# A change to a kernel

A Trainium2 kernel in raw Bass. Each change is traced through the code before it is run; then its result is given, and at the end why.

## The inputs

From the reference program:

~~~python
D_MODEL = 2048
BATCH = 1
SEQ = 256
DEPTH = 2
CHUNK = 64
Q_BLOCK = 128
ROPE_THETA = 10000.0
EPS = 1e-6
NEG = -1e30
D_MIX = D_MODEL
D_FF = 4 * D_MODEL
A_HEADS = 4
A_DQK = D_MIX // 16
A_DV = 2 * A_DQK
A_WIDTH = A_HEADS * A_DV
B_GROUPS = 4
B_CH = D_MIX // 16
B_WIDTH = B_GROUPS * B_CH
B_BLOCK = 128
C_HEADS = 4
C_DH = D_MIX // 16
C_WIDTH = C_HEADS * C_DH
IDX_HEADS = 8
IDX_DH = D_MIX // 32
TOPK_MAX = 256
IN_SIZES = (
    A_HEADS * 2 * A_DQK,
    A_HEADS * 2 * A_DQK,
    A_HEADS * A_DV,
    B_WIDTH,
    B_WIDTH,
    C_WIDTH,
    C_WIDTH,
    C_WIDTH,
    IDX_HEADS * IDX_DH,
    IDX_DH,
    IDX_HEADS,
)
N_IN = sum(IN_SIZES)
kernel_name = "hybrid_diffattn_gmlp_dsa_trunk"
_drawn_inputs = setup_inputs
def setup_inputs(seed: int = 0) -> dict:
    key = jax.random.key(seed)
    ks = jax.random.split(key, 17)
    def nrm(k, shape, s):
        return jax.random.normal(k, shape, jnp.float32) * s
    L = DEPTH
    return {
        "x": nrm(ks[0], (BATCH, SEQ, D_MODEL), 1.0),
        "c": nrm(ks[1], (BATCH, D_MODEL), 1.0),
        "w_mod": nrm(ks[2], (L, D_MODEL, 6 * D_MODEL), 0.5 * D_MODEL ** -0.5),
        "b_mod": nrm(ks[3], (L, 6 * D_MODEL), 0.01),
        "w_in": nrm(ks[4], (L, D_MODEL, N_IN), D_MODEL ** -0.5),
        "w_out": nrm(ks[5], (L, D_MIX, D_MODEL), D_MIX ** -0.5),
        "a_qnorm": 1.0 + nrm(ks[6], (L, A_DQK), 0.05),
        "a_knorm": 1.0 + nrm(ks[7], (L, A_DQK), 0.05),
        "a_lambda": nrm(ks[8], (L, 4, A_DQK), 0.1),
        "a_subln": 1.0 + nrm(ks[9], (L, A_DV), 0.05),
        "b_vnorm": 1.0 + nrm(ks[10], (L, B_WIDTH), 0.05),
        "b_ws": nrm(ks[11], (L, B_GROUPS, B_BLOCK, B_BLOCK), B_BLOCK ** -0.5),
        "b_bias": 1.0 + nrm(ks[12], (L, B_GROUPS, B_BLOCK), 0.1),
        "c_qnorm": 1.0 + nrm(ks[13], (L, C_DH), 0.05),
        "c_knorm": 1.0 + nrm(ks[14], (L, C_DH), 0.05),
        "w_ff1": nrm(ks[15], (L, D_MODEL, D_FF), D_MODEL ** -0.5),
        "w_ff2": nrm(ks[16], (L, D_FF, D_MODEL), D_FF ** -0.5),
    }
def setup_inputs(seed=0):
    import zlib
    import numpy as np
    out = dict(_drawn_inputs(seed))
    spreads = {}
    factors = {'a_qnorm': 8.0,
     'a_knorm': 8.0,
     'a_subln': 4.952,
     'b_vnorm': 8.0,
     'b_bias': 3.747,
     'c_qnorm': 8.0,
     'c_knorm': 8.0}
    for name, (base, spread) in spreads.items():
        noise = np.random.default_rng([zlib.crc32(name.encode()), seed]).standard_normal(out[name].shape)
        drawn = base * np.exp(spread * noise) if base else spread * noise
        out[name] = __import__('jax').numpy.asarray(drawn.astype(out[name].dtype))
    for name, factor in factors.items():
        out[name] = (out[name] * factor).astype(out[name].dtype)
    return out
~~~

## The kernel

This version passes the check below. Parts that the changes do not touch are left out, as marked.

~~~python
import math
from contextlib import ExitStack
import numpy as np
import concourse.bass as bass
from concourse import mybir
F32 = mybir.dt.float32
F32R = mybir.dt.float32r
I32 = mybir.dt.int32
ACT = mybir.ActivationFunctionType
ALU = mybir.AluOpType
AX = mybir.AxisListType
P = 128
D = 2048
S = 256
T = S // P
KT = D // P
DEPTH = 2
D_FF = 4 * D
CHUNK = 64
EPS = 1e-6
NEG = -1e30
TAKEN = -3e38
TOPK = S // 4
DH = 128
IDX_HEADS, IDX_DH = 8, 64
N = 512
UNIT_KT = 2
UNITS = KT // UNIT_KT
RAW_SLOTS, SPLIT_SLOTS, MOD_SLOTS = 4, 2, 4
MODW = 1024
HALF_TILES = KT
QK_SCALE = DH ** -0.5
IDX_SCALE = IDX_HEADS ** -0.5 * IDX_DH ** -0.5
GELU_A, GELU_B = 0.044715, math.sqrt(2.0 / math.pi)
IN_CHUNKS = {
# ... lines 36 to 39 left out
IN_NAMES = list(IN_CHUNKS)
N_IN_CHUNKS = len(IN_NAMES)
N_OUT_CHUNKS = D // N
UP = D // N
ROUNDS = D_FF // D
IN_UNITS = N_IN_CHUNKS * UNITS
STRAIGHT_UNITS = IN_UNITS + N_OUT_CHUNKS * UNITS
ROUND_UNITS = 2 * UP * UNITS
LAYER_UNITS = STRAIGHT_UNITS + ROUNDS * ROUND_UNITS
LAYER_CHUNKS = LAYER_UNITS // UNITS
LAYER_ACT_CHUNKS = N_IN_CHUNKS + ROUNDS * UP
LAYER_DVE_CHUNKS = N_OUT_CHUNKS + ROUNDS * UP
# ... lines 52 to 62 left out
OUT_UNITS = _out_units()
SH1, SC1, G1, SH2, SC2, G2 = range(6)
def mod_plan(l):
    params = [G1, SH2, SC2, G2] if l == 0 else [SC2, G2]
    return [(p, h, UNITS + (2 * i + h) * HALF_TILES) for i, p in enumerate(params) for h in (0, 1)]
ROUND_PARAMS = [SH1, SC1, G1, SH2]
HALVES_BEFORE = [4, 4 + len(mod_plan(0)) + 2 * ROUNDS]
ROPED = ["ck", "cq", "ak0", "aq0", "ak1", "aq1"]
def evac_at(name):
    return IN_NAMES.index(name) * UNITS + UNITS + 1
GROUPS = {"C": 46, "A0": 67, "A1": 91}
def _steps():
# ... lines 75 to 103 left out
    pe += [("z_B", 106), ("T_xB", 110)]
    pe += [("gb_0", 44), ("gb_1", 45)]
    dve += [("g_0", 46), ("g_1", 47)]
    return [[x for x in sorted(s, key=lambda x: x[1])] for s in (pe, act, dve)]
PE_SIDE, ACT_SIDE, DVE_SIDE = _steps()
def build_trunk(nc, x, c, w_mod, b_mod, w_in, w_out, a_qnorm, a_knorm, a_lambda, a_subln, b_vnorm,
                b_ws, b_bias, c_qnorm, c_knorm, w_ff1, w_ff2, rope, out):
    ctx = ExitStack()
    def sb(name, shape, dt=F32):
        return ctx.enter_context(nc.sbuf_tensor(name, shape, dt))
    def ps(name, shape):
        return ctx.enter_context(nc.psum_tensor(name, shape, F32))
    def sem(name):
        return ctx.enter_context(nc.semaphore(name))
    with ctx:
        x_sb = sb("x_sb", [P, T, D])
# ... lines 120 to 126 left out
        raw_mod = sb("raw_mod", [P, MOD_SLOTS, MODW])
        mod_acc = sb("mod_acc", [P, 2, MODW])
        gate = sb("gate", [P, D])
        stage = sb("stage", [P, 4, T * N])
        keys = sb("keys", [P, 4, S])
        queries = sb("queries", [P, 4, S])
        values = sb("values", [P, T, N])
        scores = sb("scores", [P, 4, S])
        probs_t = sb("probs_t", [P, 8, P])
        mask = sb("mask", [P, T, S])
        idx_keys = sb("idx_keys", [P, 2, S])
        square = sb("square", [P, N])
        ident = sb("ident", [P, P])
        ones = sb("ones", [P, 1])
        rope_sb = sb("rope_sb", [P, T, 2 * DH + 2 * IDX_DH])
# ... lines 142 to 145 left out
        qk_gain = sb("qk_gain", [P, 4, DH])
        sub_gain = sb("sub_gain", [P, 2 * DH])
        v_gain = sb("v_gain", [P, N])
        ws_raw = sb("ws_raw", [P, 4, P])
        ws_t = sb("ws_t", [P, 4, P])
        bias_raw = sb("bias_raw", [4, P])
        bias_t = sb("bias_t", [P, 4])
# ... lines 153 to 173 left out
        main = [ps(f"main{i}", [P, T, N]) for i in range(2)]
        aux = [ps(f"aux{i}", [P, T * N]) for i in range(2)]
        raw_loaded = [sem(f"raw_loaded{i}") for i in range(RAW_SLOTS)]
        hi_ready, lo_ready, unit_used = sem("hi_ready"), sem("lo_ready"), sem("unit_used")
        mod_loaded = [sem(f"mod_loaded{i}") for i in range(MOD_SLOTS)]
        mod_used, mod_reduced, mod_ready = sem("mod_used"), sem("mod_reduced"), sem("mod_ready")
        main_free_act, main_free_dve = sem("main_free_act"), sem("main_free_dve")
# ... lines 181 to 189 left out
        gated, x_ready = sem("gated"), sem("x_ready")
# ... lines 191 to 196 left out
        def step_value(steps, name):
            return [s for s, _ in steps].index(name) + 1
        def after_pe(eng, l, name):
            eng.wait_ge(pe_step[l], step_value(PE_SIDE, name))
        def after_act(eng, l, name):
            eng.wait_ge(act_step[l], step_value(ACT_SIDE, name))
        def after_dve(eng, l, name):
            eng.wait_ge(dve_step[l], step_value(DVE_SIDE, name))
        def mod_halves(l):
            return {u0 + i: (HALVES_BEFORE[l] + n, p, h, i)
                    for n, (p, h, u0) in enumerate(mod_plan(l)) for i in range(HALF_TILES)}
        def round_tile_at(i):
            return 2 + (i * 15) // 8
        ROUND_TILES = {round_tile_at(i): i for i in range(2 * HALF_TILES)}
        aux_of = {}
        block = ctx.enter_context(nc.Block())
        @block.tensor
        def _(pe):
            held = [None, None]
            taken = [0]
            def take_aux(key, free):
                n = taken[0] % 2
                taken[0] += 1
# ... lines 220 to 224 left out
            def act_frees(l, name):
                return act_step[l], step_value(ACT_SIDE, name)
            def dve_frees(l, name):
                return dve_step[l], step_value(DVE_SIDE, name)
            def products(slot, left_hi, left_lo, kt0, first, last, bank, width=N):
                for s in range(UNIT_KT):
                    kt = kt0 + s
                    for t in range(T):
# ... lines 233 to 239 left out
                        ins = nc.tensor.matmul(acc, lo, w_hi[:, slot, s, 0:width], start=False, stop=end)
                ins.then_inc(unit_used, 1)
            def transposes(dst, src):
                for t in range(T):
                    blocks = src(t).rearrange("p (b c) -> p b c", c=P)
                    for b in range(blocks.shape[1]):
                        at = b * S + t * P
                        ins = nc.tensor.transpose(dst[:, at:at + P], blocks[:, b, :], ident[:])
                return ins
            def mod_reduce(half, param, h, done):
                l = 0 if half < HALVES_BEFORE[0] + len(mod_plan(0)) else 1
                dst = take_aux(("mod", half), (mod_ready, half + 1))
# ... lines 252 to 359 left out
            def norm(nn):
                for g in range(4):
                    dst = take_aux(("norm", nn, g), (norm_h, 4 * nn + g + 1))
                    pe.wait_ge(norm_x, 4 * nn + g + 1)
                    transposes(dst, lambda t: stage[:, g % 2, t * N:(t + 1) * N]).then_inc(norm_t, 1)
            def ff_round(l, q, base, k_end):
                r0 = l * ROUNDS * UP + UP * q
                for k in range(2, k_end):
                    n = base + k
                    up = k % ROUND_UNITS < UP * UNITS
                    j = k // UNITS
                    pe.wait_ge(lo_ready, n + 1)
                    if k % UNITS == 0:
                        c2 = j - 2
                        if j % 8 in (0, 1, 6, 7):
                            pe.wait_ge(main_free_dve, l * LAYER_DVE_CHUNKS + N_OUT_CHUNKS + UP * q
                                       + (j - 2 - UP if j >= 6 else j - 2) + 1)
                        else:
                            pe.wait_ge(main_free_act, l * LAYER_ACT_CHUNKS + N_IN_CHUNKS + UP * q + c2 + 1)
                    if not up and k % UNITS in (0, 2, 4, 6) and j == UP:
                        pe.wait_ge(hidden_lo, r0 + (k % UNITS) // 2 + 1)
                    left = (act_hi, act_lo) if up else (mid_hi, mid_lo)
                    products(k % SPLIT_SLOTS, left[0], left[1], UNIT_KT * (k % UNITS), k % UNITS == 0,
                             k % UNITS == UNITS - 1, (l * LAYER_CHUNKS + N_IN_CHUNKS + N_OUT_CHUNKS + j) % 2)
                    if k % UNITS == 1 and 1 <= j <= UP:
                        i = j - 1
                        if l == 0:
                            free = (mod_ready, round_half(q) - 1 + i) if i < 2 else (hidden_lo, r0 + i - 1)
                        else:
                            free = (hidden_lo, r0 + i - 1)
                        pe.wait_ge(*free)
                        pe.wait_ge(hidden_ready, r0 + i + 1)
                        transposes(aux[(aux0 + i) % 2],
                                   lambda t: stage[:, 0, t * N:(t + 1) * N]).then_inc(hidden_t, 1)
                    if l == 0 and k == 36:
                        round_reduce(q, 0, r0)
                    if l == 0 and k == 62:
                        round_reduce(q, 1, r0)
            def round_half(q):
                return HALVES_BEFORE[0] + len(mod_plan(0)) + 2 * q
            def round_reduce(q, h, r0):
                pe.wait_ge(hidden_lo, r0 + 3 + h)
                pe.wait_ge(mod_used, HALF_TILES * (round_half(q) + h + 1))
                dst, cols = aux[(aux0 + h) % 2], MODW // P
                nc.tensor.matmul(dst[:, 0:cols], b_mod_sb[:, 1, :],
                                 ident[0:96, bass.ds(q * KT + h * cols, cols)], start=True, stop=False)
                for j in range(cols):
                    ins = nc.tensor.matmul(dst[:, j:j + 1], mod_acc[:, h, j * P:(j + 1) * P], ones[:],
                                           start=False, stop=(j == cols - 1))
                ins.then_inc(mod_reduced, 1)
            def g1_halves(l):
                return HALVES_BEFORE[0] + 2 if l == 0 else HALVES_BEFORE[0] + len(mod_plan(0)) + 6
# ... lines 412 to 419 left out
            for l in range(DEPTH):
# ... lines 421 to 462 left out
                for k in (0, 1):
                    pe.wait_ge(lo_ready, base + k + 1)
                    if k == 0:
                        pe.wait_ge(norm_split, 4 * (2 * l + 1) + 1)
                        pe.wait_ge(main_free_dve, l * LAYER_DVE_CHUNKS + N_OUT_CHUNKS - 1)
                    products(k, act_hi, act_lo, UNIT_KT * k, k == 0, False,
                             (l * LAYER_CHUNKS + N_IN_CHUNKS + N_OUT_CHUNKS) % 2)
                for i in (0, 1):
                    dst = take_aux(("gb2", l, i), (gate2_ready, 2 * l + i + 1))
                    if i == 0:
                        pe.wait_ge(mod_ready, HALVES_BEFORE[l] + len(mod_plan(l)))
                    gate_rows(G2, i, dst).then_inc(gate_sum, 1)
                pe.wait_ge(norm_split, 4 * (2 * l + 2))
# ... lines 476 to 486 left out
        def _(act):
            links = [0]
            def link(ins):
                links[0] += 1
                ins.then_inc(act_link, 1)
                act.wait_ge(act_link, links[0])
            def round_hi(n, n_over_slots, slot, half, width=N):
                act.wait_ge(raw_loaded[slot], 16 * (n_over_slots + 1))
                if not isinstance(n, int) or n >= SPLIT_SLOTS:
                    act.wait_ge(unit_used, n - 1)
                nc.scalar.activation(w_hi[:, half, :, 0:width], raw_w[:, slot, :, 0:width],
                                     ACT.Copy).then_inc(hi_ready, 1)
            def hi(n):
                k = n % LAYER_UNITS
                width = IN_CHUNKS[IN_NAMES[k // UNITS]][1] if k < IN_UNITS else N
                round_hi(n, n // RAW_SLOTS, n % RAW_SLOTS, n % SPLIT_SLOTS, width)
            def side(l, name):
# ... lines 504 to 507 left out
                if kind == "ev":
                    c = IN_NAMES.index(what)
                    bank, width = main[(l * LAYER_CHUNKS + c) % 2], IN_CHUNKS[what][1]
                    act.wait_ge(unit_used, l * LAYER_UNITS + UNITS * (c + 1))
                    if what in ("cv", "av0", "av1"):
                        if what != "cv":
                            after_pe(act, l, {"av0": "oC1", "av1": "oA01"}[what])
                        nc.scalar.activation(values[:], bank[:], ACT.Copy).then_inc(main_free_act, 1)
                        act.wait_ge(main_free_act, l * LAYER_ACT_CHUNKS + c + 1)
                        act.sem_inc(done, 1)
# ... lines 518 to 599 left out
            def norm(nn, x_count):
                l, second = divmod(nn, 2)
                if x_count:
                    act.wait_ge(x_ready, x_count)
                else:
                    act.wait_ge(x_loaded, 16 * T)
                    act.wait_ge(lam_dots, 1)
                for t in range(T):
                    junk = stage[:, 2 * t:2 * t + 2, :].rearrange("p a b -> p (a b)")
                    ins = nc.scalar.activation(junk, x_sb[:, t, :], ACT.Square, accum_out=row_ss[:, t:t + 1])
                ins.then_inc(norm_ss, 1)
                act.wait_ge(norm_r, nn + 1)
                shift = SH2 if second else SH1
                def rows(g):
                    if g >= 2:
                        act.wait_ge(norm_t, 4 * nn + g - 1)
                    for t in range(T):
                        ins = nc.scalar.activation(stage[:, g % 2, t * N:(t + 1) * N],
                                                   x_sb[:, t, g * N:(g + 1) * N], ACT.Copy,
                                                   scale=row_r[:, t:t + 1])
                    ins.then_inc(norm_x, 1)
                def modulate(g):
                    act.wait_ge(norm_t, 4 * nn + g + 1)
                    if g >= 2:
                        act.wait_ge(norm_split, 4 * nn + g - 1)
                    src = aux[aux_of["norm", nn, g]]
                    for j in range(4):
                        kt = 4 * g + j
                        ins = nc.scalar.activation(stage[:, 2 + g % 2, j * S:(j + 1) * S],
                                                   src[:, j * S:(j + 1) * S], ACT.Identity,
                                                   bias=mod_col[:, shift, kt:kt + 1],
                                                   scale=scale_col[:, kt:kt + 1])
                    ins.then_inc(norm_h, 1)
                rows(0)
                rows(1)
                modulate(0)
                rows(2)
                modulate(1)
                rows(3)
                modulate(2)
                modulate(3)
            def ff_round(l, q, base, k_end):
                r0 = l * ROUNDS * UP + UP * q
                for k in range(2, k_end):
                    round_hi(base + k, (l * LAYER_UNITS + STRAIGHT_UNITS) // RAW_SLOTS
                             + (ROUND_UNITS // RAW_SLOTS) * q + k // RAW_SLOTS,
                             k % RAW_SLOTS, k % SPLIT_SLOTS)
                    j, u = divmod(k, UNITS)
                    if u == 1 and 1 <= j <= UP:
                        i = j - 1
                        bank = main[(l * LAYER_CHUNKS + N_IN_CHUNKS + N_OUT_CHUNKS + i) % 2]
                        act.wait_ge(unit_used, base + UNITS * j)
                        nc.scalar.activation(stage[:, 0, :], bank[:].rearrange("p t n -> p (t n)"),
                                             ACT.Relu).then_inc(main_free_act, 1)
                        act.wait_ge(main_free_act,
                                    l * LAYER_ACT_CHUNKS + N_IN_CHUNKS + UP * q + i + 1)
                        nc.scalar.activation(stage[:, 0, :], stage[:, 0, :],
                                             ACT.Square).then_inc(hidden_ready, 1)
                    if u == 3 and 1 <= j <= UP:
                        i = j - 1
                        act.wait_ge(hidden_t, r0 + i + 1)
                        nc.scalar.activation(mid_hi[:, 4 * i:4 * i + 4, :].rearrange("p a b -> p (a b)"),
                                             aux[(aux_of["rounds", l] + i) % 2][:],
                                             ACT.Copy).then_inc(hidden_hi, 1)
# ... lines 664 to 674 left out
            nc.scalar.activation(lam[:], lam[:], ACT.Exp).then_inc(lam_exp, 1)
            for l in range(DEPTH):
                first = l * LAYER_UNITS
                hi(first)
                hi(first + 1)
                norm(2 * l, l * LAYER_DVE_CHUNKS)
                steps = list(ACT_SIDE)
                for k in range(2, STRAIGHT_UNITS + 2):
                    hi(first + k)
                    while steps and steps[0][1] <= k:
                        side(l, steps.pop(0)[0])
                assert not steps
                norm(2 * l + 1, l * LAYER_DVE_CHUNKS + N_OUT_CHUNKS)
                base = first + STRAIGHT_UNITS
                with act.Fori(0, ROUNDS - 1) as q:
                    ff_round(l, q, base + ROUND_UNITS * q, ROUND_UNITS + 2)
                q = ROUNDS - 1
                ff_round(l, q, base + ROUND_UNITS * q, ROUND_UNITS)
        @block.vector
        def _(dve):
            links = [0]
            V = nc.vector
            def link(ins):
                links[0] += 1
                ins.then_inc(dve_link, 1)
                dve.wait_ge(dve_link, links[0])
            def lo(n, slot, half, width=N):
                dve.wait_ge(hi_ready, n + 1)
                V.tensor_tensor(w_lo[:, half, :, 0:width], raw_w[:, slot, :, 0:width],
                                w_hi[:, half, :, 0:width].bitcast(F32), ALU.subtract).then_inc(lo_ready, 1)
            def straight_lo(n):
                k = n % LAYER_UNITS
                width = IN_CHUNKS[IN_NAMES[k // UNITS]][1] if k < IN_UNITS else N
                lo(n, n % RAW_SLOTS, n % SPLIT_SLOTS, width)
            def mod_tile(half, h, kt, over_slots):
                m = HALF_TILES * half + kt
                slot = kt % MOD_SLOTS
                dve.wait_ge(mod_loaded[slot], 16 * (over_slots + 1))
                acc, tile = mod_acc[:, h, :], raw_mod[:, slot, :]
                if kt == 0:
                    if not isinstance(half, int) or half >= 2:
                        dve.wait_ge(mod_reduced, half - 1)
                    V.tensor_scalar(acc, tile, c_act[:, 0:1], None, ALU.mult).then_inc(mod_used, 1)
                else:
                    dve.wait_ge(mod_used, m)
                    V.scalar_tensor_tensor(out=acc, in0=tile, scalar=c_act[:, kt:kt + 1], in1=acc,
                                           op0=ALU.mult, op1=ALU.add).then_inc(mod_used, 1)
            def mod_columns(half, param, h, src):
                dve.wait_ge(mod_reduced, half + 1)
                at = param * KT + h * (MODW // P)
                cols = mod_col[:].rearrange("p a b -> p (a b)")
                V.tensor_copy(cols[:, bass.ds(at, MODW // P)], src[:, 0:MODW // P]).then_inc(mod_ready, 1)
            def rsqrt(out, ss, inv_n, n):
                v, g, w = newton[:, 0, 0:n], newton[:, 1, 0:n], newton[:, 2, 0:n]
# ... lines 729 to 945 left out
            def norm(nn):
                l, second = divmod(nn, 2)
                V.tensor_scalar(scale_col[:], mod_col[:, SC2 if second else SC1, :], 1.0, None, ALU.add)
                dve.wait_ge(norm_ss, nn + 1)
                rsqrt(row_r[:], row_ss[:], 1.0 / D, T).then_inc(norm_r, 1)
            def split(nn):
                for g in range(4):
                    dve.wait_ge(norm_h, 4 * nn + g + 1)
                    rows = stage[:, 2 + g % 2, :].rearrange("p (a b) -> p a b", a=4)
                    kts = slice(4 * g, 4 * g + 4)
                    link(V.tensor_copy(act_hi[:, kts, :], rows))
                    V.tensor_tensor(act_lo[:, kts, :], rows, act_hi[:, kts, :].bitcast(F32),
                                    ALU.subtract).then_inc(norm_split, 1)
            def add_chunk(bank, j, used, count):
                dve.wait_ge(unit_used, used)
                cols = slice(j * N, (j + 1) * N)
                work = stage[:, 2, :].rearrange("p (t n) -> p t n", t=T)
                V.tensor_tensor(work, main[bank][:], gate[:, cols].unsqueeze(1).broadcast_to([P, T, N]),
                                ALU.mult).then_inc(main_free_dve, 1)
                dve.wait_ge(main_free_dve, count)
                V.tensor_tensor(x_sb[:, :, cols], x_sb[:, :, cols], work, ALU.add).then_inc(x_ready, 1)
            def ff_round(l, q, base, k_end):
                r0 = l * ROUNDS * UP + UP * q
                for k in range(2, k_end):
                    lo(base + k, k % RAW_SLOTS, k % SPLIT_SLOTS)
                    j, u = divmod(k, UNITS)
                    if l == 0 and k in ROUND_TILES:
                        h, kt = divmod(ROUND_TILES[k], HALF_TILES)
                        half = round_half(q) + h
                        mod_tile(half, h, kt, (HALF_TILES // MOD_SLOTS) * half + kt // MOD_SLOTS)
                    if u == 4 and 1 <= j <= UP:
                        i = j - 1
                        dve.wait_ge(hidden_hi, r0 + i + 1)
                        V.tensor_tensor(mid_lo[:, 4 * i:4 * i + 4, :].rearrange("p a b -> p (a b)"),
                                        aux[(aux_of["rounds", l] + i) % 2][:],
                                        mid_hi[:, 4 * i:4 * i + 4, :].bitcast(F32).rearrange("p a b -> p (a b)"),
                                        ALU.subtract).then_inc(hidden_lo, 1)
                    if l == 0 and k in (38, 64):
                        round_columns(l, q, 0 if k == 38 else 1)
                    if u == 1 and j > UP:
                        add_down(l, q, base, j - 1)
                if k_end == ROUND_UNITS:
                    if l == 0:
                        round_columns(l, q, 1)
                    add_down(l, q, base, 2 * UP - 1)
            def round_half(q):
                return HALVES_BEFORE[0] + len(mod_plan(0)) + 2 * q
            def round_columns(l, q, h):
                mod_columns(round_half(q) + h, q, h, aux[(aux_of["rounds", l] + h) % 2])
            def add_down(l, q, base, j):
                add_chunk((l * LAYER_CHUNKS + N_IN_CHUNKS + N_OUT_CHUNKS + j) % 2, j - UP,
                          base + UNITS * (j + 1),
                          l * LAYER_DVE_CHUNKS + N_OUT_CHUNKS + UP * q + j - UP + 1)
            dve.wait_ge(lam_loaded, 16)
            prod = stage[:, 2, 0:DEPTH * 2 * DH].rearrange("p (a b) -> p a b", b=DH)
            both = stage[:, 1, 0:DEPTH * 4 * DH].rearrange("p (a m b) -> p a m b", m=2, b=DH)
            link(V.tensor_tensor(prod, both[:, :, 0, :], both[:, :, 1, :], ALU.mult))
            V.tensor_reduce(lam[:], prod, AX.X, ALU.add).then_inc(lam_dots, 1)
            dve.wait_ge(c_exp_ready, 1)
            link(V.tensor_copy(c_raw[:], aux[aux_of["c"]][:, 0:KT]))
# ... lines 1006 to 1021 left out
            mod_columns(half, half // 2, half % 2, aux[aux_of["mod", half]])
            for l in range(DEPTH):
                first = l * LAYER_UNITS
                straight_lo(first)
                straight_lo(first + 1)
                dve.wait_ge(mod_ready, HALVES_BEFORE[l])
                norm(2 * l)
                split(2 * l)
                plan = mod_halves(l)
                steps = list(DVE_SIDE)
                finished = {IN_UNITS + i + 2: OUT_UNITS[i][0] for i in range(N_OUT_CHUNKS * UNITS)
                            if OUT_UNITS[i][3]}
                for k in range(2, STRAIGHT_UNITS + 2):
                    straight_lo(first + k)
                    if k in plan:
                        half, p, h, kt = plan[k]
                        mod_tile(half, h, kt, (HALF_TILES * half + kt) // MOD_SLOTS)
                    if k - 3 in plan and plan[k - 3][3] == HALF_TILES - 1:
                        half, p, h, _ = plan[k - 3]
                        mod_columns(half, p, h, aux[aux_of["mod", half]])
                    if k in finished:
                        j = finished[k]
                        add_chunk((l * LAYER_CHUNKS + N_IN_CHUNKS + j) % 2, j, first + k - 1,
                                  l * LAYER_DVE_CHUNKS + j + 1)
                    while steps and steps[0][1] <= k:
                        side(l, steps.pop(0)[0])
                assert not steps
                if STRAIGHT_UNITS - 1 in plan:
                    half, p, h, _ = plan[STRAIGHT_UNITS - 1]
                    mod_columns(half, p, h, aux[aux_of["mod", half]])
                dve.wait_ge(mod_ready, HALVES_BEFORE[l] + len(mod_plan(l)))
                norm(2 * l + 1)
                split(2 * l + 1)
# ... lines 1055 to 1057 left out
                                  aux[aux_of["gb2", l, i]][:]).then_inc(gate2_ready, 1)
                base = first + STRAIGHT_UNITS
                with dve.Fori(0, ROUNDS - 1) as q:
                    ff_round(l, q, base + ROUND_UNITS * q, ROUND_UNITS + 2)
                q = ROUNDS - 1
                ff_round(l, q, base + ROUND_UNITS * q, ROUND_UNITS)
        @block.gpsimd
        def _(pool):
            nc.gpsimd.memset(ident[:], 0.0).then_inc(ident_ready, 1)
            nc.gpsimd.memset(ones[:], 1.0).then_inc(zeroed, 1)
            pool.wait_ge(ident_ready, 1)
            nc.gpsimd.affine_select(out=ident[:], in_=ident[:], compare_op=ALU.not_equal, fill=1.0, base=0,
                                    pattern=[[-1, P]], channel_multiplier=1).then_inc(ident_ready, 1)
            def load_mod(l, m, kt, col):
                if not isinstance(m, int) or m >= MOD_SLOTS:
                    pool.wait_ge(mod_used, m - MOD_SLOTS + 1)
                pool.dma_start(raw_mod[:, kt % MOD_SLOTS, :],
                               w_mod[l, kt * P:(kt + 1) * P, bass.ds(col, MODW)]
                               ).then_inc(mod_loaded[kt % MOD_SLOTS], 16)
            for half in range(HALVES_BEFORE[0]):
                for kt in range(HALF_TILES):
                    load_mod(0, HALF_TILES * half + kt, kt, (half // 2) * D + (half % 2) * MODW)
            for l in range(DEPTH):
                for i, (p, h, _) in enumerate(mod_plan(l)):
                    half = HALVES_BEFORE[l] + i
                    for kt in range(HALF_TILES):
                        load_mod(l, HALF_TILES * half + kt, kt, p * D + h * MODW)
                if l == 0:
                    first = HALF_TILES * (HALVES_BEFORE[0] + len(mod_plan(0)))
                    with pool.Fori(0, ROUNDS) as q:
                        for i in range(2 * HALF_TILES):
                            h, kt = divmod(i, HALF_TILES)
                            load_mod(1, first + 2 * HALF_TILES * q + i, kt, q * D + h * MODW)
        @block.sync
        def _(sp):
            def load_unit(n, slot, src):
                if not isinstance(n, int) or n >= RAW_SLOTS:
                    sp.wait_ge(lo_ready, n - RAW_SLOTS + 1)
                width = src.shape[-1]
                sp.dma_start(raw_w[:, slot, :, 0:width],
                             src.rearrange("(s p) n -> p s n", p=P)).then_inc(raw_loaded[slot], 16)
            sp.dma_start(c_rows[:], c[0, :].rearrange("(a b) -> a b", b=P)).then_inc(c_loaded, 16)
            sp.dma_start(stage[:, 1, 0:DEPTH * 4 * DH],
                         a_lambda.rearrange("l m d -> (l m d)").partition_broadcast(P)).then_inc(lam_loaded, 16)
            sp.dma_start(b_mod_sb[:], b_mod.rearrange("l (r c) -> r l c", c=P)).then_inc(const_loaded, 16)
            sp.dma_start(rope_sb[:], rope.rearrange("(t p) n -> p t n", p=P)).then_inc(const_loaded, 16)
            for t in range(T):
                sp.dma_start(x_sb[:, t, :], x[0, t * P:(t + 1) * P, :]).then_inc(x_loaded, 16)
            for l in range(DEPTH):
                if l:
                    after_pe(sp, l - 1, PE_SIDE[-1][0])
                    after_act(sp, l - 1, ACT_SIDE[-1][0])
                    after_dve(sp, l - 1, DVE_SIDE[-1][0])
                loaded = gains_loaded[l]
                for i, gain in enumerate((a_qnorm, a_knorm, c_qnorm, c_knorm)):
                    sp.dma_start(qk_gain[:, i, :], gain[l, :].partition_broadcast(P)).then_inc(loaded, 16)
                sp.dma_start(sub_gain[:], a_subln[l, :].partition_broadcast(P)).then_inc(loaded, 16)
                sp.dma_start(v_gain[:], b_vnorm[l, :].partition_broadcast(P)).then_inc(loaded, 16)
                sp.dma_start(ws_raw[:], b_ws[l].rearrange("g i j -> i g j")).then_inc(loaded, 16)
                sp.dma_start(bias_raw[:], b_bias[l]).then_inc(loaded, 16)
                for k in range(STRAIGHT_UNITS):
                    n = l * LAYER_UNITS + k
                    if k < IN_UNITS:
                        j, u = divmod(k, UNITS)
                        col, width = IN_CHUNKS[IN_NAMES[j]]
                        src = w_in[l, UNIT_KT * P * u:UNIT_KT * P * (u + 1), col:col + width]
                    else:
                        j, kt0, _, _ = OUT_UNITS[k - IN_UNITS]
                        src = w_out[l, kt0 * P:(kt0 + UNIT_KT) * P, j * N:(j + 1) * N]
                    load_unit(n, n % RAW_SLOTS, src)
                base = l * LAYER_UNITS + STRAIGHT_UNITS
                with sp.Fori(0, ROUNDS) as q:
                    for k in range(ROUND_UNITS):
                        j, u = divmod(k, UNITS)
                        if j < UP:
                            src = w_ff1[l, UNIT_KT * P * u:UNIT_KT * P * (u + 1), bass.ds(q * D + j * N, N)]
                        else:
                            src = w_ff2[l, bass.ds(q * D + UNIT_KT * P * u, UNIT_KT * P),
                                        (j - UP) * N:(j - UP + 1) * N]
                        load_unit(base + ROUND_UNITS * q + k, k % RAW_SLOTS, src)
            for j in range(D // N):
                sp.wait_ge(x_ready, DEPTH * LAYER_DVE_CHUNKS - UP + j + 1)
                for t in range(T):
                    sp.dma_start(out[0, t * P:(t + 1) * P, j * N:(j + 1) * N],
                                 x_sb[:, t, j * N:(j + 1) * N]).then_inc(stored, 16)
            sp.wait_ge(stored, 16 * T * (D // N))
_INS = ["x", "c", "w_mod", "b_mod", "w_in", "w_out", "a_qnorm", "a_knorm", "a_lambda", "a_subln", "b_vnorm",
        "b_ws", "b_bias", "c_qnorm", "c_knorm", "w_ff1", "w_ff2"]
def rope_table():
    parts = []
    for dim in (DH, IDX_DH):
        inv = np.float32(1.0) / (np.float32(10000.0) ** (np.arange(0, dim, 2, dtype=np.float32) / np.float32(dim)))
        ang = np.arange(S, dtype=np.float32)[:, None] * inv[None, :].astype(np.float32)
        cos, sin = np.cos(ang), np.sin(ang)
        parts += [cos, cos, -sin, sin]
    return np.ascontiguousarray(np.concatenate(parts, axis=1), dtype=np.float32)
def kernel(**inputs):
    import concourse.bacc as bacc
    from concourse.bass_utils import run_bass_kernel_spmd
    nc = bacc.Bacc("TRN2", target_bir_lowering=False, num_devices=1)
    arrays = {f"in_{n}_dram": np.ascontiguousarray(inputs[n]) for n in _INS}
    arrays["in_rope_dram"] = rope_table()
    args = [nc.dram_tensor(n, a.shape, mybir.dt.from_np(a.dtype), kind="ExternalInput").ap()
            for n, a in arrays.items()]
    args.append(nc.dram_tensor("out_dram", (1, S, D), F32, kind="ExternalOutput").ap())
    build_trunk(nc, *args)
    r = run_bass_kernel_spmd(nc, [arrays], core_ids=[0])
    return r.results[0]["out_dram"]
~~~

## The check

Each version is built for the chip and then run in the instruction-level simulator with its race detector on. The run must end, and the outputs must be finite and agree with the reference within bounds. A version can fail by a data race, a semaphore race, a deadlock, NaN or inf, wrong values, a read of memory that it has not written, or a refusal by the build. The simulator fills memory that was never written with NaN and refuses most reads of bytes that still belong to an earlier tile.

## Change 1, to the kernel above

~~~diff
--- before.py
+++ after.py
@@ -26,7 +26,8 @@
 N = 512
 UNIT_KT = 2
 UNITS = KT // UNIT_KT
-RAW_SLOTS, SPLIT_SLOTS, MOD_SLOTS = 4, 2, 4
+RAW_SLOTS, SPLIT_SLOTS, MOD_SLOTS = 4, 4, 4
+AHEAD = SPLIT_SLOTS - 2
 MODW = 1024
 HALF_TILES = KT
 QK_SCALE = DH ** -0.5
@@ -104,7 +105,8 @@
     pe += [("z_B", 106), ("T_xB", 110)]
     pe += [("gb_0", 44), ("gb_1", 45)]
     dve += [("g_0", 46), ("g_1", 47)]
-    return [[x for x in sorted(s, key=lambda x: x[1])] for s in (pe, act, dve)]
+    act, dve = ([(name, at + AHEAD) for name, at in s] for s in (act, dve))
+    return [sorted(s, key=lambda x: x[1]) for s in (pe, act, dve)]
 PE_SIDE, ACT_SIDE, DVE_SIDE = _steps()
 def build_trunk(nc, x, c, w_mod, b_mod, w_in, w_out, a_qnorm, a_knorm, a_lambda, a_subln, b_vnorm,
                 b_ws, b_bias, c_qnorm, c_knorm, w_ff1, w_ff2, rope, out):
@@ -134,8 +136,8 @@
         scores = sb("scores", [P, 4, S])
         probs_t = sb("probs_t", [P, 8, P])
         mask = sb("mask", [P, T, S])
-        idx_keys = sb("idx_keys", [P, 2, S])
-        square = sb("square", [P, N])
+        idx_keys = probs_t[:].rearrange("p a b -> p (a b)")[:, 0:2 * S].rearrange("p (a b) -> p a b", a=2)
+        square = probs_t[:].rearrange("p a b -> p (a b)")[:, N:2 * N]
         ident = sb("ident", [P, P])
         ones = sb("ones", [P, 1])
         rope_sb = sb("rope_sb", [P, T, 2 * DH + 2 * IDX_DH])
@@ -146,7 +148,7 @@
         qk_gain = sb("qk_gain", [P, 4, DH])
         sub_gain = sb("sub_gain", [P, 2 * DH])
         v_gain = sb("v_gain", [P, N])
-        ws_raw = sb("ws_raw", [P, 4, P])
+        ws_raw = values[:].rearrange("p t n -> p (t n)")[:, 0:N].rearrange("p (g j) -> p g j", g=4)
         ws_t = sb("ws_t", [P, 4, P])
         bias_raw = sb("bias_raw", [4, P])
         bias_t = sb("bias_t", [P, 4])
@@ -206,7 +208,7 @@
             return {u0 + i: (HALVES_BEFORE[l] + n, p, h, i)
                     for n, (p, h, u0) in enumerate(mod_plan(l)) for i in range(HALF_TILES)}
         def round_tile_at(i):
-            return 2 + (i * 15) // 8
+            return 2 + AHEAD + (i * 15) // 8
         ROUND_TILES = {round_tile_at(i): i for i in range(2 * HALF_TILES)}
         aux_of = {}
         block = ctx.enter_context(nc.Block())
@@ -391,7 +393,7 @@
                         pe.wait_ge(hidden_ready, r0 + i + 1)
                         transposes(aux[(aux0 + i) % 2],
                                    lambda t: stage[:, 0, t * N:(t + 1) * N]).then_inc(hidden_t, 1)
-                    if l == 0 and k == 36:
+                    if l == 0 and k == 34:
                         round_reduce(q, 0, r0)
                     if l == 0 and k == 62:
                         round_reduce(q, 1, r0)
@@ -493,7 +495,7 @@
             def round_hi(n, n_over_slots, slot, half, width=N):
                 act.wait_ge(raw_loaded[slot], 16 * (n_over_slots + 1))
                 if not isinstance(n, int) or n >= SPLIT_SLOTS:
-                    act.wait_ge(unit_used, n - 1)
+                    act.wait_ge(unit_used, n - SPLIT_SLOTS + 1)
                 nc.scalar.activation(w_hi[:, half, :, 0:width], raw_w[:, slot, :, 0:width],
                                      ACT.Copy).then_inc(hi_ready, 1)
             def hi(n):
@@ -640,12 +642,12 @@
                 modulate(3)
             def ff_round(l, q, base, k_end):
                 r0 = l * ROUNDS * UP + UP * q
-                for k in range(2, k_end):
+                for k in range(2 + AHEAD, k_end):
                     round_hi(base + k, (l * LAYER_UNITS + STRAIGHT_UNITS) // RAW_SLOTS
                              + (ROUND_UNITS // RAW_SLOTS) * q + k // RAW_SLOTS,
                              k % RAW_SLOTS, k % SPLIT_SLOTS)
                     j, u = divmod(k, UNITS)
-                    if u == 1 and 1 <= j <= UP:
+                    if u == 1 + AHEAD and 1 <= j <= UP:
                         i = j - 1
                         bank = main[(l * LAYER_CHUNKS + N_IN_CHUNKS + N_OUT_CHUNKS + i) % 2]
                         act.wait_ge(unit_used, base + UNITS * j)
@@ -655,7 +657,7 @@
                                     l * LAYER_ACT_CHUNKS + N_IN_CHUNKS + UP * q + i + 1)
                         nc.scalar.activation(stage[:, 0, :], stage[:, 0, :],
                                              ACT.Square).then_inc(hidden_ready, 1)
-                    if u == 3 and 1 <= j <= UP:
+                    if u == 3 + AHEAD and 1 <= j <= UP:
                         i = j - 1
                         act.wait_ge(hidden_t, r0 + i + 1)
                         nc.scalar.activation(mid_hi[:, 4 * i:4 * i + 4, :].rearrange("p a b -> p (a b)"),
@@ -675,11 +677,11 @@
             nc.scalar.activation(lam[:], lam[:], ACT.Exp).then_inc(lam_exp, 1)
             for l in range(DEPTH):
                 first = l * LAYER_UNITS
-                hi(first)
-                hi(first + 1)
+                for k in range(2 + AHEAD):
+                    hi(first + k)
                 norm(2 * l, l * LAYER_DVE_CHUNKS)
                 steps = list(ACT_SIDE)
-                for k in range(2, STRAIGHT_UNITS + 2):
+                for k in range(2 + AHEAD, STRAIGHT_UNITS + 2 + AHEAD):
                     hi(first + k)
                     while steps and steps[0][1] <= k:
                         side(l, steps.pop(0)[0])
@@ -687,7 +689,7 @@
                 norm(2 * l + 1, l * LAYER_DVE_CHUNKS + N_OUT_CHUNKS)
                 base = first + STRAIGHT_UNITS
                 with act.Fori(0, ROUNDS - 1) as q:
-                    ff_round(l, q, base + ROUND_UNITS * q, ROUND_UNITS + 2)
+                    ff_round(l, q, base + ROUND_UNITS * q, ROUND_UNITS + 2 + AHEAD)
                 q = ROUNDS - 1
                 ff_round(l, q, base + ROUND_UNITS * q, ROUND_UNITS)
         @block.vector
@@ -956,46 +958,56 @@
                     link(V.tensor_copy(act_hi[:, kts, :], rows))
                     V.tensor_tensor(act_lo[:, kts, :], rows, act_hi[:, kts, :].bitcast(F32),
                                     ALU.subtract).then_inc(norm_split, 1)
-            def add_chunk(bank, j, used, count):
+            def gate_chunk(bank, j, used, before):
                 dve.wait_ge(unit_used, used)
+                if before is not None:
+                    dve.wait_ge(x_ready, before)
+                V.tensor_tensor(stage[:, 2, :].rearrange("p (t n) -> p t n", t=T), main[bank][:],
+                                gate[:, j * N:(j + 1) * N].unsqueeze(1).broadcast_to([P, T, N]),
+                                ALU.mult).then_inc(main_free_dve, 1)
+            def add_chunk(j, count):
                 cols = slice(j * N, (j + 1) * N)
-                work = stage[:, 2, :].rearrange("p (t n) -> p t n", t=T)
-                V.tensor_tensor(work, main[bank][:], gate[:, cols].unsqueeze(1).broadcast_to([P, T, N]),
-                                ALU.mult).then_inc(main_free_dve, 1)
                 dve.wait_ge(main_free_dve, count)
-                V.tensor_tensor(x_sb[:, :, cols], x_sb[:, :, cols], work, ALU.add).then_inc(x_ready, 1)
+                V.tensor_tensor(x_sb[:, :, cols], x_sb[:, :, cols],
+                                stage[:, 2, :].rearrange("p (t n) -> p t n", t=T), ALU.add).then_inc(x_ready, 1)
             def ff_round(l, q, base, k_end):
                 r0 = l * ROUNDS * UP + UP * q
-                for k in range(2, k_end):
+                for k in range(2 + AHEAD, k_end):
                     lo(base + k, k % RAW_SLOTS, k % SPLIT_SLOTS)
                     j, u = divmod(k, UNITS)
                     if l == 0 and k in ROUND_TILES:
                         h, kt = divmod(ROUND_TILES[k], HALF_TILES)
                         half = round_half(q) + h
                         mod_tile(half, h, kt, (HALF_TILES // MOD_SLOTS) * half + kt // MOD_SLOTS)
-                    if u == 4 and 1 <= j <= UP:
+                    if u == 4 + AHEAD and 1 <= j <= UP:
                         i = j - 1
                         dve.wait_ge(hidden_hi, r0 + i + 1)
                         V.tensor_tensor(mid_lo[:, 4 * i:4 * i + 4, :].rearrange("p a b -> p (a b)"),
                                         aux[(aux_of["rounds", l] + i) % 2][:],
                                         mid_hi[:, 4 * i:4 * i + 4, :].bitcast(F32).rearrange("p a b -> p (a b)"),
                                         ALU.subtract).then_inc(hidden_lo, 1)
-                    if l == 0 and k in (38, 64):
-                        round_columns(l, q, 0 if k == 38 else 1)
-                    if u == 1 and j > UP:
-                        add_down(l, q, base, j - 1)
+                    if l == 0 and k in (36 + AHEAD, 64 + AHEAD - 1):
+                        round_columns(l, q, 0 if k == 36 + AHEAD else 1)
+                    if u == 1 + AHEAD and j > UP:
+                        gate_down(l, q, base, j - 1)
+                    if j > UP and u == (2 + AHEAD if j < 2 * UP else 1 + AHEAD):
+                        add_down(l, q, j - 1)
                 if k_end == ROUND_UNITS:
                     if l == 0:
                         round_columns(l, q, 1)
-                    add_down(l, q, base, 2 * UP - 1)
+                    gate_down(l, q, base, 2 * UP - 1)
+                    add_down(l, q, 2 * UP - 1)
             def round_half(q):
                 return HALVES_BEFORE[0] + len(mod_plan(0)) + 2 * q
             def round_columns(l, q, h):
                 mod_columns(round_half(q) + h, q, h, aux[(aux_of["rounds", l] + h) % 2])
-            def add_down(l, q, base, j):
-                add_chunk((l * LAYER_CHUNKS + N_IN_CHUNKS + N_OUT_CHUNKS + j) % 2, j - UP,
-                          base + UNITS * (j + 1),
-                          l * LAYER_DVE_CHUNKS + N_OUT_CHUNKS + UP * q + j - UP + 1)
+            def down_count(l, q, j):
+                return l * LAYER_DVE_CHUNKS + N_OUT_CHUNKS + UP * q + j - UP
+            def gate_down(l, q, base, j):
+                gate_chunk((l * LAYER_CHUNKS + N_IN_CHUNKS + N_OUT_CHUNKS + j) % 2, j - UP,
+                           base + UNITS * (j + 1), down_count(l, q, j))
+            def add_down(l, q, j):
+                add_chunk(j - UP, down_count(l, q, j) + 1)
             dve.wait_ge(lam_loaded, 16)
             prod = stage[:, 2, 0:DEPTH * 2 * DH].rearrange("p (a b) -> p a b", b=DH)
             both = stage[:, 1, 0:DEPTH * 4 * DH].rearrange("p (a m b) -> p a m b", m=2, b=DH)
@@ -1022,27 +1034,29 @@
             mod_columns(half, half // 2, half % 2, aux[aux_of["mod", half]])
             for l in range(DEPTH):
                 first = l * LAYER_UNITS
-                straight_lo(first)
-                straight_lo(first + 1)
+                for k in range(2 + AHEAD):
+                    straight_lo(first + k)
                 dve.wait_ge(mod_ready, HALVES_BEFORE[l])
                 norm(2 * l)
                 split(2 * l)
                 plan = mod_halves(l)
                 steps = list(DVE_SIDE)
-                finished = {IN_UNITS + i + 2: OUT_UNITS[i][0] for i in range(N_OUT_CHUNKS * UNITS)
+                finished = {IN_UNITS + i + 2 + AHEAD: OUT_UNITS[i][0] for i in range(N_OUT_CHUNKS * UNITS)
                             if OUT_UNITS[i][3]}
-                for k in range(2, STRAIGHT_UNITS + 2):
+                for k in range(2 + AHEAD, STRAIGHT_UNITS + 2 + AHEAD):
                     straight_lo(first + k)
                     if k in plan:
                         half, p, h, kt = plan[k]
                         mod_tile(half, h, kt, (HALF_TILES * half + kt) // MOD_SLOTS)
-                    if k - 3 in plan and plan[k - 3][3] == HALF_TILES - 1:
-                        half, p, h, _ = plan[k - 3]
+                    if k - 3 - AHEAD in plan and plan[k - 3 - AHEAD][3] == HALF_TILES - 1:
+                        half, p, h, _ = plan[k - 3 - AHEAD]
                         mod_columns(half, p, h, aux[aux_of["mod", half]])
                     if k in finished:
                         j = finished[k]
-                        add_chunk((l * LAYER_CHUNKS + N_IN_CHUNKS + j) % 2, j, first + k - 1,
-                                  l * LAYER_DVE_CHUNKS + j + 1)
+                        count = l * LAYER_DVE_CHUNKS + j
+                        gate_chunk((l * LAYER_CHUNKS + N_IN_CHUNKS + j) % 2, j, first + k - 1 - AHEAD,
+                                   count or None)
+                        add_chunk(j, count + 1)
                     while steps and steps[0][1] <= k:
                         side(l, steps.pop(0)[0])
                 assert not steps
@@ -1058,7 +1072,7 @@
                                   aux[aux_of["gb2", l, i]][:]).then_inc(gate2_ready, 1)
                 base = first + STRAIGHT_UNITS
                 with dve.Fori(0, ROUNDS - 1) as q:
-                    ff_round(l, q, base + ROUND_UNITS * q, ROUND_UNITS + 2)
+                    ff_round(l, q, base + ROUND_UNITS * q, ROUND_UNITS + 2 + AHEAD)
                 q = ROUNDS - 1
                 ff_round(l, q, base + ROUND_UNITS * q, ROUND_UNITS)
         @block.gpsimd
@@ -1068,26 +1082,6 @@
             pool.wait_ge(ident_ready, 1)
             nc.gpsimd.affine_select(out=ident[:], in_=ident[:], compare_op=ALU.not_equal, fill=1.0, base=0,
                                     pattern=[[-1, P]], channel_multiplier=1).then_inc(ident_ready, 1)
-            def load_mod(l, m, kt, col):
-                if not isinstance(m, int) or m >= MOD_SLOTS:
-                    pool.wait_ge(mod_used, m - MOD_SLOTS + 1)
-                pool.dma_start(raw_mod[:, kt % MOD_SLOTS, :],
-                               w_mod[l, kt * P:(kt + 1) * P, bass.ds(col, MODW)]
-                               ).then_inc(mod_loaded[kt % MOD_SLOTS], 16)
-            for half in range(HALVES_BEFORE[0]):
-                for kt in range(HALF_TILES):
-                    load_mod(0, HALF_TILES * half + kt, kt, (half // 2) * D + (half % 2) * MODW)
-            for l in range(DEPTH):
-                for i, (p, h, _) in enumerate(mod_plan(l)):
-                    half = HALVES_BEFORE[l] + i
-                    for kt in range(HALF_TILES):
-                        load_mod(l, HALF_TILES * half + kt, kt, p * D + h * MODW)
-                if l == 0:
-                    first = HALF_TILES * (HALVES_BEFORE[0] + len(mod_plan(0)))
-                    with pool.Fori(0, ROUNDS) as q:
-                        for i in range(2 * HALF_TILES):
-                            h, kt = divmod(i, HALF_TILES)
-                            load_mod(1, first + 2 * HALF_TILES * q + i, kt, q * D + h * MODW)
         @block.sync
         def _(sp):
             def load_unit(n, slot, src):
@@ -1096,6 +1090,12 @@
                 width = src.shape[-1]
                 sp.dma_start(raw_w[:, slot, :, 0:width],
                              src.rearrange("(s p) n -> p s n", p=P)).then_inc(raw_loaded[slot], 16)
+            def load_mod(l, half, param, h, kt):
+                m, slot = HALF_TILES * half + kt, kt % MOD_SLOTS
+                if not isinstance(m, int) or m >= MOD_SLOTS:
+                    sp.wait_ge(mod_used, m - MOD_SLOTS + 1)
+                sp.dma_start(raw_mod[:, slot, :], w_mod[l, kt * P:(kt + 1) * P, bass.ds(param * D + h * MODW, MODW)]
+                             ).then_inc(mod_loaded[slot], 16)
             sp.dma_start(c_rows[:], c[0, :].rearrange("(a b) -> a b", b=P)).then_inc(c_loaded, 16)
             sp.dma_start(stage[:, 1, 0:DEPTH * 4 * DH],
                          a_lambda.rearrange("l m d -> (l m d)").partition_broadcast(P)).then_inc(lam_loaded, 16)
@@ -1103,6 +1103,9 @@
             sp.dma_start(rope_sb[:], rope.rearrange("(t p) n -> p t n", p=P)).then_inc(const_loaded, 16)
             for t in range(T):
                 sp.dma_start(x_sb[:, t, :], x[0, t * P:(t + 1) * P, :]).then_inc(x_loaded, 16)
+            for half in range(HALVES_BEFORE[0]):
+                for kt in range(HALF_TILES):
+                    load_mod(0, half, half // 2, half % 2, kt)
             for l in range(DEPTH):
                 if l:
                     after_pe(sp, l - 1, PE_SIDE[-1][0])
@@ -1115,6 +1118,7 @@
                 sp.dma_start(v_gain[:], b_vnorm[l, :].partition_broadcast(P)).then_inc(loaded, 16)
                 sp.dma_start(ws_raw[:], b_ws[l].rearrange("g i j -> i g j")).then_inc(loaded, 16)
                 sp.dma_start(bias_raw[:], b_bias[l]).then_inc(loaded, 16)
+                plan = mod_halves(l)
                 for k in range(STRAIGHT_UNITS):
                     n = l * LAYER_UNITS + k
                     if k < IN_UNITS:
@@ -1125,6 +1129,8 @@
                         j, kt0, _, _ = OUT_UNITS[k - IN_UNITS]
                         src = w_out[l, kt0 * P:(kt0 + UNIT_KT) * P, j * N:(j + 1) * N]
                     load_unit(n, n % RAW_SLOTS, src)
+                    if k in plan:
+                        load_mod(l, *plan[k])
                 base = l * LAYER_UNITS + STRAIGHT_UNITS
                 with sp.Fori(0, ROUNDS) as q:
                     for k in range(ROUND_UNITS):
@@ -1135,6 +1141,9 @@
                             src = w_ff2[l, bass.ds(q * D + UNIT_KT * P * u, UNIT_KT * P),
                                         (j - UP) * N:(j - UP + 1) * N]
                         load_unit(base + ROUND_UNITS * q + k, k % RAW_SLOTS, src)
+                        if l == 0 and k in ROUND_TILES:
+                            h, kt = divmod(ROUND_TILES[k], HALF_TILES)
+                            load_mod(1, HALVES_BEFORE[0] + len(mod_plan(0)) + 2 * q + h, q, h, kt)
             for j in range(D // N):
                 sp.wait_ge(x_ready, DEPTH * LAYER_DVE_CHUNKS - UP + j + 1)
                 for t in range(T):
@@ -1154,7 +1163,7 @@
 def kernel(**inputs):
     import concourse.bacc as bacc
     from concourse.bass_utils import run_bass_kernel_spmd
-    nc = bacc.Bacc("TRN2", target_bir_lowering=False, num_devices=1)
+    nc = bacc.Bacc("TRN2", target_bir_lowering=False, num_devices=1, dynamic_dma_scratch_size=1024)
     arrays = {f"in_{n}_dram": np.ascontiguousarray(inputs[n]) for n in _INS}
     arrays["in_rope_dram"] = rope_table()
     args = [nc.dram_tensor(n, a.shape, mybir.dt.from_np(a.dtype), kind="ExternalInput").ap()
~~~

### Trace

1. The diff, hunk by hunk.
 - `SPLIT_SLOTS` goes 2 to 4 and `AHEAD` = 2: `w_hi`, `w_lo`.
 - `_steps` adds 2 to every ACT and DVE position; PE positions stay.
 - `idx_keys` and `square` become views of `probs_t` (floats 0..511 and 512..1023). `ws_raw` becomes floats 0..511 of `values`.
 - `round_tile_at` moves by 2. PE `round_reduce` for h=0 moves 36 to 34.
 - `round_hi` waits `unit_used >= n - 3`.
 - ACT/DVE loops start at 4 and end 2 later; hidden-chunk work shifts to u = 3, 5, 6.
 - `add_chunk` splits into `gate_chunk` and `add_chunk`: `stage[:, 2]`, `main`, `x_sb`, `main_free_dve`, `x_ready`.
 - `mod_columns` and `finished` shift by 2.
 - `load_mod` moves from the gpsimd queue to sync: `raw_mod`, `mod_loaded`, `mod_used`.
 - `dynamic_dma_scratch_size=1024` is passed.

2. Space. A unit slot is 2*512*4 = 4096 B, so two more slots in both `w_hi` and `w_lo` add 16384 B. The three views free 2048 B each, 6144 B. The Trainium skill's SBUF page gives 16 KiB of DMA-descriptor scratch, used by SWDGE; the new argument asks for 1024 B. If honoured, the sum shrinks by 5120 B. The printed gpsimd block keeps no DMA, so nothing printed needs that ring.

3. Split slots. Unit n overwrites slot n%4, last held by n-4. `act.wait_ge(unit_used, n - SPLIT_SLOTS + 1)` gives n-3, meaning units 0..n-4 are finished. For n=4 that is 1; for n=base+3 it is base. PE used unit n-4 only after `lo_ready`, so DVE's read of `w_hi` is over too. `lo` writes `w_lo` after `hi_ready >= n+1`, inheriting the wait. PE takes `k % SPLIT_SLOTS` in rounds, and its k = 64, 65 become slots 0, 1.

4. Do the indices stay aligned modulo 4? `STRAIGHT_UNITS`, `ROUND_UNITS` = 64 and `UNITS` = 8 are all multiples of 4. The prologue `products(k, ...)` for k = 0, 1 names slots 0, 1 of a base divisible by 4, the same slots ACT fills.

5. Loop coverage. Before norm(2l), ACT and DVE do units 0..3. The straight loop does 4 up to `STRAIGHT_UNITS + 3`, handing round 0 its units 0..3. Each of three Fori trips does 4..67, and the last does 4..63. No unit is skipped or repeated. `hi(base+3)` waits `unit_used >= base`, reachable without second-norm products.

6. Can the shift make a cycle? An ACT step formerly at p followed `hi(p)`, needing `unit_used` p-1; now at p+2 it follows `hi(p+2)`, needing (p+2)-3 = p-1. Through the raw ring, `hi(p+2)` needs `lo(p-2)`, after DVE steps formerly at or before p-5; before it needed `lo(p-4)`, also behind those at or before p-5. Both lags are unchanged, so the shifted side work adds no cycle. Modulation tiles in the straight part keep their positions.

7. Straight modulation. `plan[k]` is `(half, p, h, i)` and `load_mod(l, half, param, h, kt)` takes exactly that order. Sync at k first waits `lo_ready` for k-4, then `mod_used >= m-3`, which is the tile four earlier, consumed at DVE position k-4 within a plan. DVE needs this load only after `lo(k)`, which sync issued first. For layer 0's first plan tile m = 64, the wait is 61, supplied by the initial four halves.

8. Those 64 initial loads now stand before gains and weights on sync. Do they need anything behind them? `c`, `b_mod`, `rope`, lambda and x are queued earlier, and DVE performs the initial halves before its layer loop. Its lines and PE's initial lines are partly left out; the printed part shows no gain wait. Per-slot semaphores `mod_loaded[slot]` have at most one load in flight, since reuse follows `mod_used`; increments do not mix.

9. Columns. Plan tiles are contiguous in runs of 16. Columns now come at the end tile +5. The straight range stops at `STRAIGHT_UNITS + 3`, so an end tile at `STRAIGHT_UNITS - 1` is left to the code after the loop, and an end tile 16 earlier is inside the range.

10. Round tiles. i=0 is at k=4, i=15 at 4+28 = 32, i=16 at 34, i=31 at 4+58 = 62. All lie in sync's 0..63 and in both DVE ranges. PE `k == 34` waits for tile 15 (DVE 32) and `hidden_lo` r0+3 (DVE k = 24+6 = 30). Both precede anything DVE needs from that reduction, read at k = 38. PE `k == 62` waits tile 31 at DVE 62; `lo(62)` needs only 59 used units. DVE reads h=1 at 65; `lo(65)` needs 62 used units, already issued. The last round does it after its loop.

11. Is aux free at k=34? The target is aux0's bank, last held by hidden chunk 2, freed by `hidden_lo` r0+3. Chunk 3 sits in the other bank from k=33. Next round, k=9 waits `mod_ready` of `round_half(q) - 1`, the h=0 columns; k=17 waits for h=1's.

12. Hidden chunk i=3: ACT does Relu at k=35 after `unit_used` base+32, PE transposes at k=33, ACT copies at 37, DVE subtracts at 38. PE needs `hidden_lo` r0+4 at k=38, while `lo(38)` needs 35 used units. PE's stop at k=33 has already issued 34 units, and `hi(35)` needs 32. No cycle.

13. The gate split. `gate_down` runs at k = 43, 51, 59, 67 and its add at 44, 52, 60, 67. Each gate waits `x_ready` = `down_count`, the number of adds already issued, so `stage[:, 2]` is not overwritten under an add. Each add waits `main_free_dve` = count+1, its own gate. Round 0 in layer 0: gate waits 4, add waits 5. PE's chunk j=6 waits for the gate of chunk 4 at DVE 43, and the next round's j=1 for the one at 67, which needs only 64 used units. The straight case passes `count or None`; the first has no earlier add.

14. The views. `probs_t`, `values` and `stage` are declared before the views, and all are F32. `ws_raw`: the layer 1 DMA follows the last PE, ACT and DVE side steps of layer 0, covering readers of `values`. Layer 0 has no previous holder. Inside a layer, `cv` evacuation waits `unit_used` for its chunk; the Trainium skill says matmuls complete in program order, so `ws_raw` transposes queued before those units are finished. Their position is in omitted lines of `_steps` and PE, so this stays open.

15. `square` and `idx_keys` over `probs_t`: is a norm using `square` running while PE reads C's transposed probabilities? Chunk evacuations and group C at 46 interleave, but uses of both buffers lie in left-out lines of `side`. Printed lines neither close this nor show a conflict.

16. Weighing. Slot reuse, counters, load order and the gate split close on printed waits. The riskiest access is `square` inside `probs_t`, with no printed closing line; a data race there is the main alternative, then `ws_raw` in `values`. No certain fault stands, so the forecast is a pass with moderate confidence.

Verdict before the run: it passes the check (chance of passing: 69 in 100).

### Result

The version passed the check.

## Why change 1 passed

A near version deadlocked:

~~~text
DeadlockException: Deadlock detected!
simulate(): machine quiescent with 30 timeline(s) still parked — deadlock:
  core 0 I-13253: parked on SemWait { wait: SyncWait { sync_type: semaphore, id: 137, ant_name: Some("x_ready"), wait_mode: sem_ge_reg, wait_value: None, wait_reg: Some("DVE_tmp_13200") }, receive_overhead_ns: 7 }
  core 0 I-17838: parked on SemWait { wait: SyncWait { sync_type: semaphore, id: 96, ant_name: Some("barrier_Pool_Activation_PE_DVE_SP_gather"), wait_mode: sem_ge_imm, wait_value: Some(4), wait_reg: None }, receive_overhead_ns: 8 }
[cut]
~~~

From that version to this one:

~~~diff
--- before.py
+++ after.py
@@ -991,5 +991,5 @@
                     if u == 1 + AHEAD and j > UP:
                         gate_down(l, q, base, j - 1)
-                    if u == 2 + AHEAD and j > UP:
+                    if j > UP and u == (2 + AHEAD if j < 2 * UP else 1 + AHEAD):
                         add_down(l, q, j - 1)
                 if k_end == ROUND_UNITS:
~~~

The easiest place to break is the last down chunk of each looped round. `for k in range(2 + AHEAD, k_end)` with `k_end` = `ROUND_UNITS + 2 + AHEAD` runs k = 4..67, so in j = 8 the largest u is 3. Gates run at u = 3 (k = 43, 51, 59, 67). The adds run at u = 4 for j = 5, 6, 7 (k = 44, 52, 60), and `u == (2 + AHEAD if j < 2 * UP else 1 + AHEAD)` brings the fourth to k = 67, after its gate.

The near version asked for u = 4 at j = 8, which is k = 68, outside the loop. In layer 0, `x_ready` is 4 before the rounds and only 7 after round 0. The first gate of round 1 waits for `down_count` = 8, and the only instructions that could raise it stand behind that wait on the same queue. The message shows a wait on `x_ready` through `DVE_tmp_13200`, a register value as a `Fori` round gives; it is likely that gate.

In the passing version round 0 ends at 8. The last round has its own `add_down(l, q, 2 * UP - 1)` after the loop. The rule comes from the code: each awaited count needs an increment issued earlier or on a queue that can still run.

The trace in hindsight. The forecast was right. Step 13 decided it: gates at 43, 51, 59, 67, adds at 44, 52, 60, 67, and a gate wait equal to the adds already issued. That is the line the near version lacked, though step 13 did not say what an add at k = 68 would do. Steps 14 and 15 rested on left-out lines and stayed open, yet step 16 ranked `square` inside `probs_t` as the riskiest access. The result settles those two doubts for the simulator's race detector and value check; a chip run is not run. It likewise settles the scratch reduction of step 2 for the build.

To carry over. When a software-pipelined loop body is shifted and one step is split in two, compute the last k of the loop and check that every `u` condition is still met there, then compare the increments of one full round with the count that the next round's first wait expects.
